# A change to a kernel

A Trainium2 kernel in Tile. Each change is traced through the code before it is run; then its result is given, and at the end why.

## The inputs

From the reference program:

~~~python
D_MODEL = 1024
BATCH = 1
SEQ = 256
DEPTH = 1
EPS = 1e-6
D_RNN = D_MODEL
RNN_BLOCKS = 8
RNN_BW = D_RNN // RNN_BLOCKS
CONV_W = 4
LRU_C = 8.0
N_HEADS = 8
HEAD_DIM = 128
D_ATT = N_HEADS * HEAD_DIM
MOBA_BLOCK = 256
MOBA_TOPK = 3
Q_CHUNK = 16
ROPE_DIMS = HEAD_DIM // 4
ROPE_THETA = 500000.0
N_BRANCH = 2
D_BRANCH = D_MODEL
D_IN = 2 * D_RNN + 3 * D_ATT + N_BRANCH * D_MODEL
N_EXPERTS = 32
TOP_K = 4
D_FF = D_MODEL
SWIGLU_LIMIT = 7.0
SWIGLU_ALPHA = 1.702
EXPERT_ROWS = 256
kernel_name = 'hybrid_rglru_moba_moe_adaln'
_drawn_inputs = setup_inputs
def setup_inputs(seed: int = 0) -> dict:
    key = jax.random.key(seed)
    ks = jax.random.split(key, 32)
    f32 = jnp.float32
    L = DEPTH
    def nrm(k, shape, scale):
        return jax.random.normal(k, shape, f32) * scale
    u = jax.random.uniform(ks[13], (L, D_RNN), f32, 0.9, 0.999)
    a0 = u ** (1.0 / LRU_C)
    return {
        'x': nrm(ks[0], (BATCH, SEQ, D_MODEL), 1.0),
        'c': nrm(ks[1], (BATCH, D_MODEL), 1.0),
        'positions': jnp.tile(jnp.arange(SEQ, dtype=jnp.int32)[None, :], (BATCH, 1)),
        'ada_w': nrm(ks[2], (L, D_MODEL, 6 * D_MODEL), 0.5 * D_MODEL ** -0.5),
        'ada_b': nrm(ks[3], (L, 6 * D_MODEL), 0.01),
        'norm1_g': 1.0 + nrm(ks[4], (L, D_MODEL), 0.02),
        'norm2_g': 1.0 + nrm(ks[5], (L, D_MODEL), 0.02),
        'w_in': nrm(ks[6], (L, D_MODEL, D_IN), D_MODEL ** -0.5),
        'conv_w': nrm(ks[7], (L, CONV_W, D_RNN), CONV_W ** -0.5),
        'conv_b': nrm(ks[8], (L, D_RNN), 0.01),
        'w_rg_a': nrm(ks[9], (L, RNN_BLOCKS, RNN_BW, RNN_BW), RNN_BW ** -0.5),
        'b_rg_a': nrm(ks[10], (L, D_RNN), 0.01),
        'w_rg_x': nrm(ks[11], (L, RNN_BLOCKS, RNN_BW, RNN_BW), RNN_BW ** -0.5),
        'b_rg_x': nrm(ks[12], (L, D_RNN), 0.01),
        'lru_lambda': jnp.log(a0) - jnp.log1p(-a0),
        'q_norm_g': 1.0 + nrm(ks[14], (L, HEAD_DIM), 0.02),
        'k_norm_g': 1.0 + nrm(ks[15], (L, HEAD_DIM), 0.02),
        'b_gate': nrm(ks[16], (L, N_BRANCH, D_MODEL), 0.01),
        'w_branch': nrm(ks[17], (L, N_BRANCH, D_BRANCH, D_MODEL), D_BRANCH ** -0.5),
        'w_out': nrm(ks[18], (L, D_MODEL, D_MODEL), D_MODEL ** -0.5),
        'w_router': nrm(ks[19], (L, D_MODEL, N_EXPERTS), D_MODEL ** -0.5),
        'b_router': nrm(ks[20], (L, N_EXPERTS), 0.01),
        'w_up': nrm(ks[21], (L, N_EXPERTS, D_MODEL, 2 * D_FF), D_MODEL ** -0.5),
        'b_up': nrm(ks[22], (L, N_EXPERTS, 2 * D_FF), 0.01),
        'w_down': nrm(ks[23], (L, N_EXPERTS, D_FF, D_MODEL), D_FF ** -0.5),
        'b_down': nrm(ks[24], (L, N_EXPERTS, D_MODEL), 0.01),
    }
def setup_inputs(seed=0):
    import zlib
    import numpy as np
    out = dict(_drawn_inputs(seed))
    spreads = {}
    factors = {'ada_b': 3.302,
     'norm1_g': 8.0,
     'norm2_g': 13.838,
     'conv_b': 5.976,
     'b_rg_a': 46.395,
     'b_rg_x': 40.402,
     'q_norm_g': 8.0,
     'k_norm_g': 8.0,
     'b_gate': 35.416,
     'b_router': 33.352,
     'b_up': 55.957,
     'b_down': 200.0}
    for name, (base, spread) in spreads.items():
        noise = np.random.default_rng([zlib.crc32(name.encode()), seed]).standard_normal(out[name].shape)
        drawn = base * np.exp(spread * noise) if base else spread * noise
        out[name] = __import__('jax').numpy.asarray(drawn.astype(out[name].dtype))
    for name, factor in factors.items():
        out[name] = (out[name] * factor).astype(out[name].dtype)
    return out
~~~

## The kernel

This version passes the check below. Parts that the changes do not touch are left out, as marked.

~~~python
from contextlib import ExitStack
import concourse.bass as bass
import concourse.tile as tile
from concourse import mybir
F32 = mybir.dt.float32
F32R = mybir.dt.float32r
BF16 = mybir.dt.bfloat16
I32 = mybir.dt.int32
AF = mybir.ActivationFunctionType
ALU = mybir.AluOpType
AX = mybir.AxisListType
ET = mybir.EngineType
PSUM = bass.MemoryType.PSUM
P = 128
D = 1024
S = 256
NT = S // P
KB = D // P
NH = 8
HD = 128
NE = 32
CAP = 64
# ... lines 23 to 25 left out
RING_A = 6
RING_C = 6
BOXES = 8
# ... lines 29 to 83 left out
class Estimate:
# ... lines 85 to 90 left out
    def add(self, name, dur):
# ... lines 92 to 97 left out
def body(ctx, tc, x, smalls, rowv, pos, ada, w_in, w_rg, w_br, w_out, w_router,
# ... lines 99 to 102 left out
    V, A = Timed(nc.vector, est, "dve"), Timed(nc.scalar, est, "act")
    G, T = Timed(nc.gpsimd, est, "pool"), Timed(nc.tensor, est, "pe")
    ctx.enter_context(tc.manual_schedule())
    const = ctx.enter_context(tc.tile_pool(name="const", bufs=1))
    ringA = ctx.enter_context(tc.tile_pool(name="ringA", bufs=1))
    def load(src, h, pool, tag="gran"):
        g = pool.tile([P, 2048], F32, tag=tag, name="gran")
        nc.sync.dma_start(g, src[:, 2048 * h:2048 * h + 2048])
        return g
    fl, fx, fps = (ExitStack() for _ in range(3))
    frX = ctx.enter_context(tc.tile_pool(name="frX", bufs=1))
# ... lines 114 to 122 left out
    nc.scalar.dma_start(rv, bass.AP(tensor=rowv.tensor, offset=rowv.offset, ap=[[0, P], [1, RVW]]))
# ... lines 124 to 129 left out
    G.iota(jp, pattern=[[1, P]], base=0, channel_multiplier=-1, allow_small_or_imprecise_dtypes=True)
    ident = const.tile([P, P], F32, name="ident")
    V.tensor_scalar(ident, jp, 0.0, None, op0=ALU.is_equal)
# ... lines 133 to 141 left out
    V.tensor_scalar(silc, silc, 0.5, None, op0=ALU.mult)
    silr = frC.tile([P, D], F32, name="silr")
    frL = fl.enter_context(tc.tile_pool(name="frL", bufs=1))
# ... lines 145 to 152 left out
    big = ctx.enter_context(tc.tile_pool(name="big", bufs=1, side="right", reuse_waits="tile"))
# ... lines 154 to 175 left out
        def grab(self, name, shape, dt=F32, pools=None):
# ... lines 177 to 211 left out
        at = max([t for t, s in S4.free if s[0] == i], default=0.0)
# ... lines 213 to 222 left out
    PM = Slots(*[(psf, f"mm_{i}") for i in range(4)])
    P1 = Slots(*[(psf, f"ps_{i}") for i in range(4)])
    T4, T1 = [P, 4, S], [P, 512]
    def acopy(o, i):
        A.activation(o, i, AF.Copy)
# ... lines 228 to 252 left out
    held, free_a = [], [f"g{i}" for i in range(RING_A)]
    for g in free_a:
        ringA.tile([P, 2048], F32, tag=g, name="gran")
# ... lines 256 to 285 left out
        if key in held:
# ... lines 287 to 326 left out
    h1h = big.tile([P, KB, S], F32R, tag="b0", name="h1h")
# ... lines 328 to 334 left out
        V.tensor_tensor(h1[k][1], hk, h1[k][0].bitcast(F32), op=ALU.subtract)
# ... lines 336 to 343 left out
        V.tensor_tensor(lo, piece, hi.bitcast(F32), op=ALU.subtract)
# ... lines 345 to 409 left out
        at, end = est.ready, 0.0
# ... lines 411 to 428 left out
        def __init__(self, key, kind, hl, ks=range(KB), end=None, need=None, pre=None, src=PM):
# ... lines 430 to 491 left out
    sel = const.tile([96, NE], BF16, name="sel")
    sel4 = frC.tile([P, NE], F32, name="sel4")
    iota = const.tile([P, CAP], F32, name="iota")
# ... lines 495 to 511 left out
        V.tensor_scalar(t2, t1, 2.0, None, op0=ALU.add)
        V.reciprocal(t2, t2)
        G.tensor_tensor(t1, t1, t2, op=ALU.mult)
        G.tensor_tensor(t2, t1, t1, op=ALU.mult)
# ... lines 516 to 519 left out
        G.tensor_tensor(sp2, sp2, t1, op=ALU.mult)
        G.tensor_scalar(sp2, sp2, 2.0, None, op0=ALU.mult)
        G.tensor_scalar(t0, t0, 0.0, None, op0=ALU.max)
        G.tensor_tensor(sp2, sp2, t0, op=ALU.add)
        G.tensor_scalar(spm4, sp2, -4.0, None, op0=ALU.mult)
        G.tensor_scalar(sp2, sp2, 2.0, None, op0=ALU.mult)
# ... lines 526 to 562 left out
        V.tensor_scalar(maskb, jp, 0.0, NEG, op0=ALU.is_gt, op1=ALU.mult)
        V.tensor_scalar(trib, jp, 0.0, None, op0=ALU.is_gt)
# ... lines 565 to 570 left out
        G.iota(iota, pattern=[[1, CAP]], base=1, channel_multiplier=0, allow_small_or_imprecise_dtypes=True)
# ... lines 572 to 574 left out
    def ada_cols(i):
        pool = i > 3
        for h in range(2):
# ... lines 578 to 582 left out
            for j in range(2):
# ... lines 584 to 591 left out
                else:
                    V.scalar_tensor_tensor(w[:, j, :], w[:, j, :], 1.0, silr, op0=ALU.mult, op1=ALU.mult,
                                           accum_out=mods[:, c + j:c + j + 1])
# ... lines 595 to 628 left out
    def rnn(g, grp):
# ... lines 630 to 647 left out
        for b in range(4):
# ... lines 649 to 651 left out
            T.matmul(pr[:, S:], wrg[g][:, 1, b, :], xc[:, b, :], start=False, stop=True, skip_group_check=True)
            yield "act"
            tha = yield from S2.take("tha", [P, S])
            A.activation(tha, pr[:, :S], AF.Tanh, scale=0.5, bias=hba[:, n:n + 1])
            yield "act"
            A.activation(thx[:, b, :], pr[:, S:], AF.Tanh, scale=0.5, bias=hbx[:, n:n + 1])
# ... lines 658 to 665 left out
        V.scalar_tensor_tensor(a_, a_, 1.0, s_, op0=ALU.add, op1=ALU.mult)
# ... lines 667 to 669 left out
        V.scalar_tensor_tensor(thx, thx, 1.0, xc, op0=ALU.add, op1=ALU.mult)
# ... lines 671 to 679 left out
    def rnn_tail(g):
        yield from wait("sqrt")
        a_, thx, s_ = hs[g]
        V.scalar_tensor_tensor(s_, a_, 1.0, s_, op0=ALU.add, op1=ALU.mult)
        V.memset(s_[:, :, 0:1], 1.0)
        yield "dve"
        V.scalar_tensor_tensor(thx, thx, 0.5, s_, op0=ALU.mult, op1=ALU.mult)
        yield "dve"
        for b in range(4):
            V.tensor_tensor_scan(s_[:, b, :], a_[:, b, :], thx[:, b, :], 0.0, op0=ALU.mult, op1=ALU.add)
# ... lines 690 to 693 left out
    def qk_norm(n, gname, dst, grp):
# ... lines 695 to 698 left out
        for t in range(NT):
            sq = frL.tile([P, 4, HD], BF16, tag="sq", name="sq", bufs=1)
            for j in range(4):
                A.activation(sq[:, j, :], pv[t][:, j, :], AF.Square, accum_out=ssq[:, t, j:j + 1])
            yield "act"
        for t in range(NT):
            rows.append((yield from S2.take("qrow", [P, 4, HD])))
# ... lines 706 to 708 left out
        for t in range(NT):
            V.tensor_tensor(rows[t], pv[t], rq[:, t, :].unsqueeze(2).to_broadcast([P, 4, HD]), op=ALU.mult)
# ... lines 711 to 715 left out
        for t in range(NT):
            ro = frL.tile([P, 2, 4, 2 * HALF], F32, tag="ro", name="ro", bufs=1)
            c2, s2 = (a[:, t] for a in turn[gname])
            G.tensor_tensor(ro[:, 0], rows[t][:, :, :2 * HALF],
                            c2.rearrange("p a b -> p (a b)").unsqueeze(1).to_broadcast([P, 4, 2 * HALF]), op=ALU.mult)
            for hf in range(2):
                G.tensor_tensor(ro[:, 1, :, hf * HALF:(hf + 1) * HALF], rows[t][:, :, (1 - hf) * HALF:(2 - hf) * HALF],
                                s2[:, hf, :].unsqueeze(1).to_broadcast([P, 4, HALF]), op=ALU.mult)
            G.tensor_tensor(rows[t][:, :, :2 * HALF], ro[:, 0], ro[:, 1], op=ALU.add)
            yield "pool"
        dst[n] = yield from S4.take("qk", T4, pools=QKV1 if n else QKV)
        for t in range(NT):
            tp = yield from P1.take("tp", T1)
            for j in range(4):
                T.transpose(tp[:, j * P:(j + 1) * P], rows[t][:, j, :], ident)
# ... lines 731 to 742 left out
    def attend(hp):
# ... lines 744 to 747 left out
        for t in range(NT):
            L = (t + 1) * P
            ps = yield from P1.take("sc", T1)
            for i in range(2):
                h = 2 * (hp % 2) + i
                T.matmul(ps[:, i * S:i * S + L], qT[n][:, h, t * P:(t + 1) * P], kT[n][:, h, :L],
                         start=i == 0, stop=False, skip_group_check=True)
                T.matmul(ps[:, i * S + t * P:i * S + L], identb, maskb, start=False, stop=True, skip_group_check=True)
            yield "dve"
            pr = yield from S2.take("prob", [P, 2, S])
            prs.append(pr)
# ... lines 759 to 763 left out
            for i in range(2):
                A.activation(pr[:, i, :L], sv[:, i, :], AF.Exp, bias=mx[:, i:i + 1], accum_out=sm_[:, i:i + 1])
# ... lines 766 to 773 left out
        for i in range(2):
            h = 2 * (hp % 2) + i
            tp = yield from P1.take("tp", T1)
            T.transpose(tp[:, :P], prs[0][:, i, :P], ident)
            T.transpose(tp[:, P:2 * P], prs[1][:, i, :P], ident)
            T.transpose(tp[:, 2 * P:3 * P], prs[1][:, i, P:], ident)
# ... lines 780 to 789 left out
            while ya[n] is None:
                yield "W"
            c = slice(h * P, (h + 1) * P)
            po = yield from P1.take("po", T1)
            T.matmul(po[:, :S], v_sb[n][:, 0, c], pT[:, :S], start=True, stop=False, skip_group_check=True)
            T.matmul(po[:, P:S], v_sb[n][:, 1, c], pT[:, S:], start=False, stop=True, skip_group_check=True)
# ... lines 796 to 798 left out
            copy(hi, po[:, :S])
            yield "dve"
            V.tensor_tensor(lo, po[:, :S], hi.bitcast(F32), op=ALU.subtract)
            P1.give(po)
# ... lines 803 to 808 left out
    def gelu_mul(g, grp):
# ... lines 810 to 812 left out
        tt = yield from S4.take("tt", T4, pools=(6, 7, frL, frX))
        A.activation(tt, gr_, AF.Square)
        yield "dve"
        A.activation(tt, tt, AF.Copy, scale=0.044715, bias=1.0)
        yield "dve"
        V.tensor_tensor(tt, tt, gr_, op=ALU.mult)
        yield "act"
        A.activation(tt, tt, AF.Tanh, scale=0.7978845608028654)
        yield "dve"
        V.scalar_tensor_tensor(tt, tt, 1.0, gr_, op0=ALU.add, op1=ALU.mult)
# ... lines 823 to 825 left out
        V.scalar_tensor_tensor(tt, tt, 0.5, hrnn[g], op0=ALU.mult, op1=ALU.mult)
# ... lines 827 to 830 left out
        acopy(hi, tt)
        yield "dve"
        V.tensor_tensor(lo, tt, hi.bitcast(F32), op=ALU.subtract)
        S4.give(tt)
# ... lines 835 to 837 left out
    g2b = const.tile([P, 2, 512], F32, name="g2b")
    bup = const.tile([96, 2 * D], BF16, name="bup")
    bdn = const.tile([96, D], BF16, name="bdn")
    S2_SPARE = 6
    def bias3(dst, src, n, *after):
        yield from wait(*after)
        c = n // NE
        while len(S2.free) < S2_SPARE:
            yield "W"
        b0_ = S2.grab("b0", T1)
        b0, bps = b0_[:n], [S2.grab("bp", T1, BF16) for _ in range(3)]
        G.dma_start(b0, src.rearrange("e (c j) -> (e c) j", j=512))
        yield 9.0
        for i in range(3):
            bp = bps[i][:n]
            V.tensor_copy(bp, b0)
            yield "dve"
            if i < 2:
                V.tensor_tensor(b0, b0, bp, op=ALU.subtract)
# ... lines 857 to 862 left out
    wr = frC.tile([P, KB, NE], F32, name="wr")
    crow = frC.tile([P, NE], F32, name="crow")
    def router_prep():
# ... lines 866 to 869 left out
        cb = [S2.grab("cb", [P, 4, P]) for _ in range(2)]
        for k in range(KB):
            G.tensor_copy(cb[k // 4][:, k % 4, :], shift(1, k).to_broadcast([P, P]))
        yield 9.0
        pc = yield from P1.take("rg", T1)
        for k in range(KB):
            T.matmul(pc[:, :NE], cb[k // 4][:, k % 4, :], wr[:, k, :], start=k == 0, stop=k == KB - 1)
        S2.give(*cb)
        yield "dve"
        V.tensor_tensor(crow, pc[:, :NE], rv[:, RV["brouter"][0]:RV["brouter"][1]], op=ALU.add)
        P1.give(pc)
        G.tensor_tensor(wr, wr, A2.unsqueeze(2).to_broadcast([P, KB, NE]), op=ALU.mult)
    def gates(br, g, grp):
        th = yield from S4.take("gate", T4, pools=GATE)
# ... lines 884 to 891 left out
    def zmul(br, g, grp):
        yield from wait(("th", br, g))
        th, m0 = ths[br, g], ths[0, g]
        for h in range(2):
            c = slice(2 * h, 2 * h + 2)
            pz = grp.ps[h].rearrange("p (b s) -> p b s", s=S)
            V.scalar_tensor_tensor(th[:, c], th[:, c], 1.0, pz, op0=ALU.add, op1=ALU.mult)
# ... lines 899 to 902 left out
            V.tensor_tensor(m0[:, c], m0[:, c], th[:, c], op=ALU.add)
            yield "act"
            if not h:
                yield from wait(("done", "b", 1))
                t = big.tile([P, 8, S], F32R, tag=f"b{2 + g}", name="halves")
# ... lines 908 to 911 left out
            V.scalar_tensor_tensor(ml[:, c], m0[:, c], 0.5, mh[:, c].bitcast(F32), op0=ALU.mult, op1=ALU.subtract)
# ... lines 913 to 918 left out
    def scale_out(n):
        yield from wait(("g1b", n))
        for k in range(KB):
# ... lines 922 to 943 left out
    X0 = Group(("i", 0), "t", h1, end=lambda grp: rnn(0, grp), need=lambda k: [("h1", k)], src=P1)
    X1 = Group(("i", 1), "t", h1, end=lambda grp: rnn(1, grp), need=lambda k: [("h1", k)], src=P1)
# ... lines 946 to 952 left out
    place = {c: n for n, c in enumerate(load_order)}
    def first_steps():
        nxt, t, steps = {g: 0 for g in SIDE}, 0.0, []
        while any(k < KB for k in nxt.values()):
# ... lines 957 to 959 left out
            g = min((g for g in nxt if nxt[g] < KB), key=lambda g: (at(g), SIDE.index(g)))
            t = at(g) + 1.35
            steps.append((start[g], nxt[g]))
# ... lines 963 to 966 left out
    first = first_steps()
    order = qk[0][2:] + gr_g + qk[1]
    for br in range(2):
        for g in range(2):
            order.append(Group(("i", 10 + 2 * br + g), "t", h1, end=lambda grp, br=br, g=g: gates(br, g, grp)))
        for g in range(2):
            order.append(Group(("b", 2 * br + g), "t", yparts(ya if br else yr), end=z_end(br, g),
                               need=(lambda k: [("ya", k)]) if br else (lambda k: [("yr", k // 4)])))
    order.sort(key=lambda g: later.index(g.key))
    BA = "i10 i11".split()
    est.ready = 0.0
    for i in range(4):
        spawn(ada_cols(i), i - 4)
    for i in range(4, 12):
        spawn(ada_cols(i), 1)
    spawn(prep(), 9)
    for n in range(2):
        if str(n) in SO:
            spawn(scale_out(n), 2)
    spawn(router_prep(), 20)
    for dst, src, n, after in ((bup, b_up, P, BA[0]), (bdn, b_down, 64, BA[1])):
        spawn(bias3(dst, src, n, ("done", after[0], int(after[1:]))), 20)
    for g in range(2):
        spawn(rnn_tail(g), 12 + g)
    spawn(sqrt_both(), 12)
# ... lines 992 to 1002 stand in the diff
        yv = Y[:, t, 512 * n:512 * n + 512]
        if str(n) not in SO:
            V.tensor_tensor(ps[t], ps[t], g1b[:, n, :], op=ALU.mult)
        V.tensor_tensor(yv, yv, ps[t], op=ALU.add)
    x2, r2b = [], const.tile([P, 3, NT], BF16, name="r2b")
    def move(eng, o, i):
        acopy(o, i) if eng is A else eng.tensor_copy(o, i)
    def x2_hi(t, h, xd, eng):
        c = slice(512 * h, 512 * h + 512)
        xd.append(S2.grab("xd", T1))
        move(eng, x2[0][:, t, c], Y[:, t, c])
    def x2_sub(t, h, xd, eng):
        c = slice(512 * h, 512 * h + 512)
        eng.tensor_tensor(xd[0], Y[:, t, c], x2[0][:, t, c], op=ALU.subtract)
    def x2_mid(t, h, xd, eng):
        move(eng, x2[1][:, t, 512 * h:512 * h + 512], xd[0])
    def x2_lo(t, h, xd, eng):
        c = slice(512 * h, 512 * h + 512)
        eng.tensor_tensor(x2[2][:, t, c], xd[0], x2[1][:, t, c], op=ALU.subtract)
        S2.give(xd[0])
    def wo_end(grp):
        yield from wait(("g1b", 0), ("g1b", 1))
        for t in range(NT):
            resid(0, t, grp.ps)
            grp.src.give(grp.ps[t])
            ready["r0", t] = est.ready
            yield "dve"
    nxt_src = [(w_up[e, j] if j < 4 else w_down[e, j - 4]) for e in range(NE) for j in range(6)]
    final, PIECES = [], [slice(*map(int, v.split("-"))) for v in "0-256 256-512".split()]
    slots, eg, free_box = [], [], [6, 1, 2, 3, 0, 7, 5, 4]
    turns = BOXES + RING_A + RING_C
    def load_to(n):
        for i in range(len(eg), min(n, 2 * len(nxt_src))):
            if i < 2 * len(nxt_src) - 2:
                eg.append(load(nxt_src[i // 2], i % 2, *slots[i % turns]))
            else:
                pool, tag = (*slots[i % turns], "gran")[:2]
                eg.append(pool.tile([P, 2048], F32, tag=tag, name="gran"))
            dma[0] = max(dma[0], clock["pe"] + 1.5) + 2.92
        if len(eg) == 2 * len(nxt_src) and not final:
            final.append(True)
            src = nxt_src[-1].rearrange("p (h i q d) -> p h i q d", h=2, i=2, q=2)
            for c in PIECES:
                for h in range(2):
                    nc.sync.dma_start(eg[h - 2].rearrange("p (i q d) -> p i q d", i=2, q=2)[:, :, :, c], src[:, h, :, :, c])
    FREE_AT = {0: [("done", *g.key) for g in order if g.hl is h1], 2: [("done", "o", 1)], 4: [("done", "b", 2), ("done", "b", 3)],
# ... lines 1049 to 1052 left out
    def advance():
        for i in list(free_box):
            if (not seq or dma[0] < clock["pe"] + LEAD) and box_free(i) and S4.drop(i):
                free_box.remove(i)
                slots.append((big, f"b{i}"))
                load_to(len(slots))
        while free_a and in_ring[0] > ring_size() and (not seq or dma[0] < clock["pe"] + LEAD):
            in_ring[0] -= 1
            slots.append((ringA, free_a.pop(0)))
            load_to(len(slots))
    in_ring = [RING_A]
    wo = [Group(("o", n), "r", lambda k: tuple(m[:, k % 4, :] for m in mix[k // 4]), end=wo_end if n == 0 else None,
                need=lambda k: [("mix", k // 4, k % 4 // 2)],
                pre=lambda k, n=n: [("so", n, k)] if str(n) in SO else [], src=P1 if n else PM) for n in range(2)]
    wo[1].late.append(None)
# ... lines 1068 to 1071 left out
    nmx = col(NT, "nmx", const)
    m8 = frC.tile([P, NT, 8], F32, name="m8")
    m8x = frC.tile([P, NT, 8], F32, name="m8x")
    mr = frC.tile([P, NT, NE], F32, name="mr")
    lgT = S2.grab("lgT", [P, NT, P])
    G.memset(m8x, 3e38)
    assert S4.drop(frX)
    x2.extend(frX.tile([P, NT, D], BF16, tag=f"x4_{i}", name="x2", bufs=1) for i in range(3))
    x1T = [S4.grab("x1T", T4, pools=(frL,)) for n in range(2)]
    pl = [P1.grab("pl", T1) for t in range(NT)]
    def turn_rows(n, t, tp):
        tp.append(PM.grab("tp", T1))
        yv = Y[:, t, 512 * n:512 * n + 512]
        for j in range(4):
            T.transpose(tp[0][:, j * P:(j + 1) * P], yv[:, j * P:(j + 1) * P], ident)
# ... lines 1087 to 1089 left out
    def squares(n, t, eng):
        sq = S2.grab("sq2", T1)
        yv = Y[:, t, 512 * n:512 * n + 512]
        if eng is A:
            A.activation(sq, yv, AF.Square, accum_out=ssn[:, t, n:n + 1])
        else:
            eng.scalar_tensor_tensor(sq, yv, 1.0, yv, op0=ALU.mult, op1=ALU.mult, accum_out=ssn[:, t, n:n + 1])
        S2.give(sq)
    def logits(n, t):
        for q in range(4):
            T.matmul(pl[t][32 * q:32 * q + 32, :P], wr[:, 4 * n + q, :], x1T[n][:, q, t * P:(t + 1) * P],
# ... lines 1101 to 1103 left out
    def turn_logits(t):
        T.matmul(pl[t][:, P:P + NE], lgT[:, t, :], sel4, start=True, stop=True, skip_group_check=True)
    def mean_rows(t):
        r = r2[:, t:t + 1]
        V.tensor_tensor(r, ssn[:, t, 0:1], ssn[:, t, 1:2], op=ALU.add)
        V.tensor_scalar(r, r, 1.0 / D, EPS, op0=ALU.mult, op1=ALU.add)
# ... lines 1110 to 1112 left out
    def pick(i, t):
        if i == 0:
            V.scalar_tensor_tensor(lg[:, t, :], pl[t][:, P:P + NE], r2[:, t:t + 1], crow, op0=ALU.mult, op1=ALU.add)
# ... lines 1116 to 1121 left out
        else:
            V.tensor_tensor(Mb[:, t, :], mr[:, t], lg[:, t, :], op=ALU.not_equal)
    pp = PM.grab("pp", T1)[:, :3 * NE].rearrange("p (a b) -> p a b", b=NE)
    oh0 = const.tile([P, NT, CAP], BF16, name="oh0")
    def resid1(t):
        resid(1, t, wo[1].ps)
        wo[1].src.give(wo[1].ps[t])
    def places(t):
        for r in range(t, 3):
            T.matmul(pp[:, r, :], trib if r == t else onesb, Mb[:, t, :], start=t == r == 0, stop=t == 1 and r == 2,
                     skip_group_check=True)
    r2d = col(NT, "r2d")
    def split_scales():
        G.tensor_copy(r2b[:, 0, :], r2)
        G.tensor_tensor(r2d, r2, r2b[:, 0, :], op=ALU.subtract)
        G.tensor_copy(r2b[:, 1, :], r2d)
        G.tensor_tensor(r2b[:, 2, :], r2d, r2b[:, 1, :], op=ALU.subtract)
    def first_places():
        V.scalar_tensor_tensor(posn, pp[:, :NT, :], 1.0, Mb, op0=ALU.add, op1=ALU.mult)
        for t in range(NT):
            V.tensor_scalar(oh0[:, t, :], iota, posn[:, t, 0:1], None, op0=ALU.is_equal)
    tasks = {}
    LOW = [(("pool", 1.1),), (("pool", 1.1),)]
    def task(key, deps, fn, *engs):
        tasks[key] = deps, fn, engs
    for i, args in enumerate(wo[1].late[1:]):
        task(("o", i), [("o", i - 1)] * (i > 0), lambda _, args=args: rstep(*args), ("pe", 0.64))
    for t in range(NT):
        task(("r", 1, t), [("o", 3)] * t, lambda _, t=t: resid1(t), ("dve", 0.73 if "1" in SO else 1.33))
        for n in range(2):
            tp, xd, r = [], [], [("r", n, t)]
            task(("T", n, t), r, lambda _, tp=tp, n=n, t=t: turn_rows(n, t, tp), ("pe", 0.43))
            task(("X", n, t), [("T", n, t)], lambda e, tp=tp, n=n, t=t: take_rows(n, t, tp, e), ("act", 0.48), ("dve", 0.6))
            task(("L", n, t), [("X", n, t)] + [("L", 0, t)] * n, lambda _, n=n, t=t: logits(n, t), ("pe", 0.29))
            task(("sq", n, t), r, lambda e, n=n, t=t: squares(n, t, e), ("act", 0.61), ("dve", 0.65))
            task(("hi", n, t), r, lambda e, xd=xd, n=n, t=t: x2_hi(t, n, xd, e), ("act", 0.52), ("dve", 0.33))
            task(("sub", n, t), [("hi", n, t)], lambda e, xd=xd, n=n, t=t: x2_sub(t, n, xd, e), ("dve", 0.6), *LOW[n])
            task(("mid", n, t), [("sub", n, t)], lambda e, xd=xd, n=n, t=t: x2_mid(t, n, xd, e), ("act", 0.52), ("dve", 0.33))
            task(("lo", n, t), [("mid", n, t)], lambda e, xd=xd, n=n, t=t: x2_lo(t, n, xd, e), ("dve", 0.6), *LOW[n])
        task(("ms", t), [("sq", 0, t), ("sq", 1, t)], lambda _, t=t: mean_rows(t), ("dve", 0.27))
        task(("rs", t), [("ms", t)], lambda _, t=t: scale_rows(t), ("pool", 0.47))
        task(("lc", t), [("L", 1, t)], lambda e, t=t: copy_logits(t, e), ("act", 0.16), ("dve", 0.2))
        task(("lt", t), [("lc", t)], lambda _, t=t: turn_logits(t), ("pe", 0.15))
        for i, dur in enumerate((0.16, 0.10, 0.07, 0.11, 0.10)):
# ... lines 1166 to 1172 stand in the diff
    for key in reversed(list(tasks)):
        tail[key] = min(d for _, d in tasks[key][2]) + 0.13 + max([tail[k] for k in tail if key in tasks[k][0]], default=0.0)
    LAZY = 0.4
    ends = {("r", 0, t): ready["r0", t] for t in range(NT)}
    at = dict(clock)
    objs = {"dve": V, "act": A, "pool": G, "pe": T}
    while len(ends) < len(tasks) + NT:
        best = None
        for key, (deps, fn, engs) in tasks.items():
            if key in ends or any(d not in ends for d in deps):
                continue
            when = max([0.0] + [ends[d] + 0.13 for d in deps])
            end, start, eng = min((max(at[e], when) + d, max(at[e], when), e) for e, d in engs)
            if best is None or start - LAZY * tail[key] < best[0]:
                best = start - LAZY * tail[key], key, eng, end
# ... lines 1188 to 1194 stand in the diff
    fl.close()
    fx.close()
    ringC = ctx.enter_context(tc.tile_pool(name="ringC", bufs=1, side="right", reuse_waits="tile"))
    assert len(eg) == BOXES + RING_A
    for i in reversed(range(RING_C)):
        slots.insert(BOXES + RING_A, (ringC, f"c{i}"))
        ringC.tile([P, 2048], F32, tag=f"c{i}", name="gran")
# ... lines 1202 to 1219 stand in the diff
        oh = al(wk, [P, NT, P], BF16, "oh")[:, :, :n]
        for t in range(NT):
            for i, (e, off) in enumerate(pairs):
# ... lines 1223 to 1230 stand in the diff
            for t in range(NT):
                T.matmul(pr, r2b[:, i, t:t + 1].to_broadcast([P, P]), oh[:, t, :], start=i == 0 and t == 0,
# ... lines 1233 to 1239 stand in the diff
                k = 4 * hh + j
                for i in range(3):
                    for t in range(NT):
                        T.matmul(pg[:, j, :n], x2[i][:, t, k * P:(k + 1) * P], oh[:, t, :],
                                 start=j == 0 and i == 0 and t == 0, stop=i == 2 and t == NT - 1, skip_group_check=True)
            V.tensor_tensor(pg[:, :, :n], pg[:, :, :n], rs.unsqueeze(1).to_broadcast([P, 4, n]), op=ALU.mult)
            for j in range(4):
                k = 4 * hh + j
                if j % 2:
                    V.tensor_scalar(xT[:, k, :], pg[:, j, :n], A2[:, k:k + 1], shift(1, k), op0=ALU.mult, op1=ALU.add)
                else:
                    A.activation(xT[:, k, :], pg[:, j, :n], AF.Identity, scale=A2[:, k:k + 1], bias=shift(1, k))
        return xT
    def swiglu(ac, gl, n):
        gm = al(wk, [P, 256], F32, "gm")[:, :n]
        V.tensor_scalar(gm, gl[:, :n], 7.0, None, op0=ALU.min)
        V.tensor_scalar(ac, gl[:, n:2 * n], 7.0, -7.0, op0=ALU.min, op1=ALU.max)
# ... lines 1257 to 1266 stand in the diff
                return src[:, base + q * 512:base + (q + 1) * 512]
            v = src[:, base + (q // 2) * 512:base + (q // 2 + 1) * 512].rearrange("p (a c) -> p a c", a=2)
            return v[:, :, (q % 2) * P:(q % 2 + 1) * P]
        def outp(q):
            o = pu[w * q:w * q + w, :nn]
            return o if ng == 2 else o.rearrange("p (a c) -> p a c", a=2)
        for q in range(ng):
            T.matmul(outp(q), selb, cols(bup, p * D, q), start=True, stop=False, skip_group_check=True,
                     tile_position=(0, w * q))
        for k in range(KB):
            if k == 5 and early is not None:
                early()
            for q in range(ng):
                T.matmul(outp(q), xT[:, k, c0:c0 + w], cols(wu[4 * p + k // 2], (k % 2) * D, q),
                         start=False, stop=k == KB - 1, skip_group_check=True, tile_position=(0, w * q))
# ... lines 1282 to 1295 stand in the diff
            for i, f in enumerate((e, e + 1, e)):
# ... lines 1297 to 1307 stand in the diff
    def act_T(ac, w):
        ng = P // w
        pt_ = bank("tt")
        nj = 2 if ng == 2 else 1
        for j in range(nj):
            T.transpose(pt_[:, j * P:(j + 1) * P], ac[:, j * P:(j + 1) * P], ident)
        aT = al(wk, [P, 4, CAP], F32, "aT", 2)
        if ng == 2:
            acopy(aT.rearrange("p (h j) s -> p h j s", h=2), pt_[:, :256].rearrange("p (j h s) -> p h j s", j=2, h=2))
        else:
            acopy(aT[:, :, :w], pt_[:, :P].rearrange("p (q s) -> p q s", q=4))
        return aT
    def down_parts(pds, w, odd):
        n = D * w // P
        return [(pds[q] if w == CAP else pds[0], (q + odd) % (P // w) * w, slice(q * n, q * n + n)) for q in range(P // w)]
    def down(pds, aT, wdp, w, p, odd=0, ks=range(4), cs=slice(0, 512)):
        for i in ks:
            for pd, r, c in down_parts(pds, w, odd):
                n = min(D * w // P, cs.stop) - cs.start
                T.matmul(pd[r:r + w, cs.start:cs.start + n], aT[:, i, :w],
# ... lines 1328 to 1334 stand in the diff
    def scatter(og, i, ds, c):
        for t in range(NT):
            sc = bank(f"sc{t}")[:, :c.stop - c.start]
            T.matmul(sc, og[:, 2 * i + t, :], ds, start=True, stop=True)
            yv = Y[:, t, c]
            V.tensor_tensor(yv, yv, sc, op=ALU.add)
    def scaled(pds, q):
# ... lines 1342 to 1383 stand in the diff
    pend, pds = None, None
    def finish(q):
        scatter(pend[0], q, pend[2], slice(512 * q, 512 * q + 512))
    for e in range(NE):
        odd, last = e % 2, e == NE - 1
        c0 = 0 if odd or e == 0 else CAP
        b0 = 12 * e
        wu, wd = eg[b0:b0 + 8], (eg[b0 + 8:b0 + 10], eg[b0 + 10:b0 + 12])
        acs, aTs = [], []
        for p in range(2):
            acs.append(al(wk, [P, 256], F32, "ac", 2))
            up(e, xT, c0, wu, CAP, p, acs[p], finish if pend else None,
               (lambda: aTs.append(act_T(acs[0], CAP))) if p else None)
            if pend and p == 0:
# ... lines 1398 to 1407 stand in the diff
            window = slots_of_pair(e - 1)
        if last:
            break
        down(pds, aTs[0], wd[0], CAP, 0, odd)
        aT1 = act_T(acs[1], CAP)
        if not odd:
            xT = gather(*onehot([(e + 1, 0), (e + 2, 0)] if e + 2 < NE else [(e + 1, 0)], CAP))
# ... lines 1415 to 1421 stand in the diff
    down(pds, aTs[0], wd[0], CAP, 0, odd, range(2, 4))
    ds = al(wk, [P, KB, P], F32, "xT").rearrange("p (q a) s -> p q (a s)", q=2)
    def finish_cols(c):
        for t in range(NT):
            sc = bank(f"sc{t}").rearrange("p (q a) -> p q a", q=2)[:, :, :c.stop - c.start]
            for q in range(2):
                T.matmul(sc[:, q], og[:, 2 * q + t, :], ds[:, q, c], start=q == 0, stop=q == 1, skip_group_check=True)
            yv = Y[:, t, :].rearrange("p (q a) -> p q a", q=2)[:, :, c]
            V.tensor_tensor(yv, yv, sc, op=ALU.add)
            nc.sync.dma_start(out[t * P:(t + 1) * P, :].rearrange("p (q a) -> p q a", q=2)[:, :, c], yv)
    for n, c in enumerate(PIECES):
        down(pds, aT1, wd[1], CAP, 1, odd, cs=c)
        for q in range(2):
            V.tensor_tensor(ds[:, q, c], pds[q][:, c], g2b[:, q, c], op=ALU.mult)
        if n:
            finish_cols(PIECES[n - 1])
    finish_cols(PIECES[-1])
def layout(i):
    import numpy as np
    def a(n):
        return np.ascontiguousarray(i[n])
    def colv(v):
        return v.reshape(-1, P).T
    ab = a("ada_b")[0].reshape(6, D)
    abp = ab.reshape(6, KB, P)
    abp = np.concatenate([np.stack([abp[[0, 1]], abp[[3, 4]]]).transpose(0, 2, 1, 3).reshape(-1), abp[[2, 5]].reshape(-1)])
# ... lines 1448 to 1457 left out
    w_in = a("w_in")[0].reshape(KB, P, 14, 512).transpose(2, 1, 0, 3).reshape(14, P, 4096)
    w_in = w_in[[0, 1, 4, 5, 6, 7, 8, 9, 2, 3, 10, 11, 12, 13]]
    w_rg = np.stack([a("w_rg_a")[0], a("w_rg_x")[0]]).reshape(2, 2, 4, P, P).transpose(1, 3, 0, 2, 4)
    w_br = a("w_branch")[0].reshape(2, KB, P, 2, 512).transpose(0, 3, 2, 1, 4).reshape(4, P, 4096)
    w_out = a("w_out")[0].reshape(KB, P, 2, 512).transpose(2, 1, 0, 3).reshape(2, P, 4096)
    w_router = a("w_router")[0].reshape(KB, P, NE).transpose(1, 0, 2)
    wu = a("w_up")[0].reshape(NE, 2, 4, P, 2, 2, 2, 256)
    wu = wu.transpose(0, 5, 1, 3, 2, 6, 4, 7).reshape(NE, 4, P, 4096)
    bu = a("b_up")[0].reshape(NE, 2, 2, 2, 256).transpose(0, 2, 3, 1, 4).reshape(NE, 2 * D)
    wd = a("w_down")[0].reshape(NE, 2, 4, P, D).transpose(0, 1, 3, 2, 4).reshape(NE, 2, P, 4096)
    return {
        "x": a("x")[0], "smalls": sm, "rowv": rowv, "pos": a("positions")[0].reshape(NT, P).T, "ada": ada,
        "w_in": w_in, "w_rg": w_rg, "w_br": w_br, "w_out": w_out, "w_router": w_router,
        "w_up": wu, "b_up": bu, "w_down": wd, "b_down": a("b_down")[0],
    }
def kernel(**inputs):
# ... lines 1474 to 1478 left out
    for name, v in layout(inputs).items():
        v = np.ascontiguousarray(v)
        arrays[f"in_{name}"] = v
        args[name] = nc.dram_tensor(f"in_{name}", v.shape, mybir.dt.from_np(v.dtype), kind="ExternalInput").ap()
    args["out"] = nc.dram_tensor("out", (S, D), F32, kind="ExternalOutput").ap()
# ... lines 1484 to 1486 left out
    return r.results[0]["out"].reshape(1, S, D)
~~~

## The check

Each version is built for the chip and then run in the instruction-level simulator with its race detector on. The run must end, and the outputs must be finite and agree with the reference within bounds. A version can fail by a data race, a semaphore race, a deadlock, NaN or inf, wrong values, a read of memory that it has not written, or a refusal by the build. The simulator fills memory that was never written with NaN and refuses most reads of bytes that still belong to an earlier tile. Tile gives a tile its slot at its first write; tiles of one tag take their slots in the order in which the code first writes them, while other ready work may be reordered; a deadlock over slots is found when the kernel is built. The race detector takes semaphore waits and drains, with what follows from them, as order. Queue order serves between TensorE's matmuls and transposes, except in the row-tile case below; on another engine it does not order a compute instruction's write after an earlier compute instruction's read, whatever the distance. It also counts as data races, when nothing orders them, two engines on one PSUM bank and 32-partition quadrant, reads included; two matmuls from different row tiles of one tiling mode into one bank and quadrant; and two Pool instructions in which different Q7 cores both read or both write the same 16 partitions, the cores being counted from each operand's start partition. A wait on an engine's compute instruction covers its earlier compute instructions. Most reads of SBUF or PSUM bytes last written under another tensor's name are refused, padding included.

## Change 1, to the kernel above

~~~diff
--- before.py
+++ after.py
@@ -992,11 +992,10 @@
     Y = x_sb
     ssn = frC.tile([P, NT, 2], F32, name="ssn")
     gate = const.tile([P, NT, NE], F32, name="gate")
-    Mk = const.tile([P, NT, NE], F32, name="Mk")
     Mb = const.tile([P, NT, NE], BF16, name="Mb")
     posn = const.tile([P, NT, NE], F32, name="posn")
     gsum = col(NT, "gsum", const)
-    cnt = const.tile([1, NE], I32, name="cnt")
+    cnt = const.tile([P, NE], F32, name="cnt")
     r2 = col(NT, "r2", const)
     lg = frC.tile([P, NT, NE], F32, name="lg")
     def resid(n, t, ps):
@@ -1166,7 +1165,7 @@
             task(("pick", i, t), [("pick", i - 1, t)] if i else [("lt", t), ("rs", t)], lambda _, i=i, t=t: pick(i, t), ("dve", dur))
         task(("pp", t), [("pick", 4, t)] + [("pp", 0)] * t, lambda _, t=t: places(t), ("pe", 0.08))
     task("r2b", [("rs", 0), ("rs", 1)], lambda _: split_scales(), ("pool", 0.8))
-    task("cnt", [("pp", 1)], lambda _: acopy(cnt, pp[0:1, 2, :]), ("act", 0.1))
+    task("cnt", [("pp", 1)], lambda _: acopy(cnt, pp[:, 2, :]), ("act", 0.1))
     task("posn", [("pp", 1)], lambda _: first_places(), ("dve", 0.6))
     task("end", ["posn", "cnt", "r2b"] + [("lo", n, t) for n in range(2) for t in range(NT)], lambda _: None, ("pe", 1.0))
     tail = {}
@@ -1188,7 +1187,6 @@
         _, key, eng, end = best
         at[eng] = ends[key] = end
         tasks[key][1](objs[eng])
-    V.tensor_copy(Mk, Mb)
     V.tensor_scalar(nmx, m8[:, :, 0], -1.0, None, op0=ALU.mult)
     G.tensor_copy(gate, lg)
     fps.close()
@@ -1202,18 +1200,15 @@
     wk = ctx.enter_context(tc.tile_pool(name="wk", bufs=1, reuse_waits="tile"))
     pse = ctx.enter_context(tc.tile_pool(name="pse", bufs=1, space=PSUM))
     load_to(turns)
-    SUB = 32
+    MORE_AT = 16
     cache = [None]
-    def al(pool, shape, dt, tag, bufs=1, key=None):
+    def al(pool, shape, dt, tag, bufs=1):
         if cache[0] is None:
             return pool.tile(shape, dt, tag=tag, name=tag, bufs=bufs)
-        key = key or tag
-        if key not in cache[0]:
-            cache[0][key] = pool.tile(shape, dt, tag=tag, name=tag, bufs=bufs)
-        return cache[0][key]
+        if tag not in cache[0]:
+            cache[0][tag] = pool.tile(shape, dt, tag=tag, name=tag, bufs=bufs)
+        return cache[0][tag]
     def bank(key):
-        if cache[0] is not None:
-            key = {"tt": "ga1", "dn": "ga0", "up1": "ga1", "sc0": "up0", "sc1": "ga1"}.get(key, key)
         return al(pse, [P, 512], F32, *{"tt": ("tt", 2), "sc0": ("ga0",), "sc1": ("ga1",)}.get(key, (key,)))
     def onehot(pairs, w):
         n = w * len(pairs)
@@ -1223,8 +1218,6 @@
                 V.tensor_scalar(oh[:, t, i * w:(i + 1) * w], iota[:, :w], float(off), posn[:, t, e:e + 1],
                                 op0=ALU.add, op1=ALU.is_equal)
         return oh, n
-    def spare(a, b):
-        return al(wk, [P, 512], F32, "ds")[:, :a * b].rearrange("p (a b) -> p a b", a=a)
     def gather(oh, n):
         pr = bank("tt")[:, :n]
         for i in range(3):
@@ -1233,7 +1226,7 @@
                          stop=i == 2 and t == NT - 1)
         rs = al(wk, [P, 256], F32, "gm")[:, :n]
         acopy(rs, pr)
-        xT = al(wk, [P, KB, P], F32, "xT")[:, :, :n] if n > SUB else spare(KB, n)
+        xT = al(wk, [P, KB, P], F32, "xT")[:, :, :n]
         for hh in range(2):
             pg = bank(f"ga{hh}").rearrange("p (a b) -> p a b", b=P)
             for j in range(4):
@@ -1257,10 +1250,12 @@
         A.activation(gl[:, :n], gm, AF.Sigmoid, scale=1.702)
         V.scalar_tensor_tensor(ac, ac, 1.0, gm, op0=ALU.add, op1=ALU.mult)
         V.tensor_tensor(ac, ac, gl[:, :n], op=ALU.mult)
+    def bias_row(e):
+        return sel[:, e:e + 1] if isinstance(e, int) else e
     def up(e, xT, c0, wu, w, p, ac, mid=None, early=None):
         ng = P // w
         nn = D // ng
-        selb = sel[:, e:e + 1].to_broadcast([96, w])
+        selb = bias_row(e).to_broadcast([96, w])
         pu = bank(f"up{p}")
         def cols(src, base, q):
             if ng == 2:
@@ -1282,14 +1277,6 @@
         if mid is not None:
             mid(p)
         swiglu(ac, pu, nn // 2)
-    def slots_of(e, off):
-        pg = al(wk, [P, NT, 224], F32, "pg")
-        G.memset(pg, 0.0)
-        for t in range(NT):
-            o = pg[:, t, P - SUB:P]
-            V.tensor_scalar(o, iota[:, :SUB], float(off), posn[:, t, e:e + 1], op0=ALU.add, op1=ALU.is_equal)
-            V.tensor_scalar(o, o, gate[:, t, e:e + 1], None, op0=ALU.mult)
-        return lambda q, t: pg[:, t, P - SUB - SUB * q:2 * P - SUB - SUB * q]
     def slots_of_pair(e):
         pg = al(wk, [P, NT, 224], F32, "pg")
         for t in range(NT):
@@ -1297,11 +1284,11 @@
                 V.tensor_scalar(pg[:, t, CAP * i:CAP * i + CAP], iota, posn[:, t, f:f + 1], gate[:, t, f:f + 1],
                                 op0=ALU.is_equal, op1=ALU.mult)
         return lambda q, t: pg[:, t, CAP * q:CAP * q + P]
-    def scat_mats(window, h=0):
+    def scat_mats(window):
         po = bank("tt").rearrange("p (a b) -> p a b", b=P)
         for i in range(2):
             for t in range(NT):
-                T.transpose(po[:, 2 * i + t, :], window(2 * h + i, t), ident)
+                T.transpose(po[:, 2 * i + t, :], window(i, t), ident)
         og = al(wk, [P, 4, P], F32, "og")
         acopy(og, po)
         return og
@@ -1328,7 +1315,7 @@
                          wdp[i // 2][:, i % 2 * D + c.start + cs.start:i % 2 * D + c.start + cs.start + n],
                          start=False, stop=p == 1 and i == 3, skip_group_check=True, tile_position=(0, r))
     def down_bias(e, pds, w, odd=0):
-        selb = sel[:, e:e + 1].to_broadcast([96, w])
+        selb = bias_row(e).to_broadcast([96, w])
         for pd, r, c in down_parts(pds, w, odd):
             T.matmul(pd[r:r + w, :D * w // P], selb, bdn[:, c], start=True, stop=False, skip_group_check=True,
                      tile_position=(0, r))
@@ -1342,42 +1329,100 @@
         ds = al(wk, [P, 512], F32, "ds")
         V.tensor_tensor(ds, pds[q], g2b[:, q, :], op=ALU.mult)
         return ds
-    engs = [ET.PE, ET.DVE, ET.Activation, ET.Pool]
-    def beyond(e, c, wu, wd):
-        x_ = gather(*onehot([(e, CAP + SUB * c)], SUB))
+    LISTED, MAX_MORE = 3 * NE, (4 * S - 1) // CAP
+    turn_no = wk.tile([P, LISTED], BF16, name="turn_no")
+    more_of = wk.tile([1, 16], I32, name="more_of")
+    n_more = wk.tile([1, 1], I32, name="n_more")
+    def list_more():
+        li = al(wk, [P, 4, P], F32, "og")[:, :, :LISTED]
+        one, tmp, turns_, flags = (li[:, i, :] for i in range(4))
+        other = al(wk, [P, 2, P], F32, "pg")[:, :, :LISTED]
+        of_expert, skipped = (other[:, i, :] for i in range(2))
+        G.memset(one, 1.0)
+        G.iota(of_expert, pattern=[[0, 3], [1, NE]], base=0, channel_multiplier=0, allow_small_or_imprecise_dtypes=True)
+        G.iota(skipped, pattern=[[CAP, 3], [0, NE]], base=CAP, channel_multiplier=0, allow_small_or_imprecise_dtypes=True)
+        for m in range(3):
+            c = slice(m * NE, (m + 1) * NE)
+            V.tensor_tensor(flags[:, c], cnt, skipped[:, c], op=ALU.is_gt)
+        V.tensor_tensor_scan(turns_, one, flags, 0.0, op0=ALU.mult, op1=ALU.add)
+        V.tensor_copy(n_more, turns_[0:1, LISTED - 1:LISTED])
+        V.tensor_tensor(turn_no, turns_, flags, op=ALU.mult)
+        ids = al(wk, [P, 16], F32, "ids")
+        V.memset(ids[0:1, :], 0.0)
+        for j in range(MAX_MORE):
+            V.scalar_tensor_tensor(tmp[0:1, :], turn_no[0:1, :], float(j + 1), of_expert[0:1, :], op0=ALU.is_equal,
+                                   op1=ALU.mult, accum_out=ids[0:1, j:j + 1])
+        V.tensor_copy(more_of, ids[0:1, :])
+    def place_more(j):
+        li = al(wk, [P, 4, P], F32, "og")[:, :, :LISTED]
+        mine, tmp, skipped = (li[:, i, :] for i in range(3))
+        G.iota(skipped, pattern=[[CAP, 3], [0, NE]], base=CAP, channel_multiplier=0, allow_small_or_imprecise_dtypes=True)
+        cols = al(wk, [P, 16], F32, "ids")
+        V.tensor_scalar(mine, turn_no, float(j + 1), None, op0=ALU.is_equal)
+        V.scalar_tensor_tensor(tmp, mine, 1.0, skipped, op0=ALU.mult, op1=ALU.mult, accum_out=cols[:, 0:1])
+        for m in (1, 2):
+            V.tensor_tensor(mine[:, :NE], mine[:, :NE], mine[:, m * NE:(m + 1) * NE], op=ALU.add)
+        for t in range(NT):
+            V.scalar_tensor_tensor(tmp[:, :NE], mine[:, :NE], 1.0, posn[:, t, :], op0=ALU.mult, op1=ALU.mult,
+                                   accum_out=cols[:, 2 + t:3 + t])
+            V.tensor_scalar(cols[:, 2 + t:3 + t], cols[:, 2 + t:3 + t], cols[:, 0:1], None, op0=ALU.subtract)
+            V.scalar_tensor_tensor(tmp[:, :NE], mine[:, :NE], 1.0, gate[:, t, :], op0=ALU.mult, op1=ALU.mult,
+                                   accum_out=cols[:, 4 + t:5 + t])
+        V.scalar_tensor_tensor(tmp[:96, :NE], mine[:96, :NE], 1.0, sel, op0=ALU.mult, op1=ALU.mult,
+                               accum_out=cols[:96, 6:7])
+        row = al(wk, [96, 1], BF16, "row")
+        V.tensor_copy(row, cols[:96, 6:7])
+        return cols, row
+    def one_more(j):
+        e = nc.values_load(more_of[0:1, j:j + 1], engines=[ET.SP], min_val=0, max_val=NE - 1)
+        w = []
+        for n in range(12):
+            pool, tag = (*slots[(len(eg) + n) % turns], "gran")[:2]
+            w.append(al(pool, [P, 2048], F32, tag))
+            src, i = (w_up, n // 2) if n < 8 else (w_down, n // 2 - 4)
+            src = src[bass.ds(e, 1), i].rearrange("a p c -> (a p) c")
+            nc.sync.dma_start(w[n], src[:, 2048 * (n % 2):2048 * (n % 2) + 2048])
+        cols, row = place_more(j)
+        oh = al(wk, [P, NT, P], BF16, "oh")[:, :, :CAP]
+        for t in range(NT):
+            V.tensor_scalar(oh[:, t, :], iota, cols[:, 2 + t:3 + t], None, op0=ALU.is_equal)
+        x_ = gather(oh, CAP)
         og = al(wk, [P, 4, P], F32, "og")
-        acs = [og[:, p, :] for p in range(2)]
+        acs = [og[:, 2 * p:2 * p + 2, :].rearrange("p a b -> p (a b)") for p in range(2)]
         for p in range(2):
-            up(e, x_, 0, wu, SUB, p, acs[p])
-        window = slots_of(e, CAP + SUB * c)
-        pd = bank("dn")
-        down_bias(e, [pd], SUB)
+            up(row, x_, 0, w[:8], CAP, p, acs[p])
+        pds = [al(pse, [P, 512], F32, f"dn{q}") for q in range(2)]
+        down_bias(row, pds, CAP)
         for p in range(2):
-            down([pd], act_T(acs[p], SUB), wd[p], SUB, p)
-        ds = al(wk, [P, 512], F32, "ds")[:, :256]
-        for q in range(4):
-            r = slice(SUB * q, SUB * q + SUB)
-            V.tensor_tensor(ds[r], pd[r, :256], g2b[r, q // 2, q % 2 * 256:q % 2 * 256 + 256], op=ALU.mult)
-        for h in range(2):
-            og = scat_mats(window, h)
-            for i in range(2):
-                q = 2 * h + i
-                scatter(og, i, ds, slice(256 * q, 256 * q + 256))
-    def over(e, wu, wd):
-        cv = nc.values_load(cnt[0:1, e:e + 1], engines=engs, min_val=0, max_val=S)
-        def level(c):
-            with tc.If(cv > CAP + SUB * c):
-                beyond(e, c, wu, wd)
-                if CAP + SUB * (c + 1) < S:
-                    level(c + 1)
+            down(pds, act_T(acs[p], CAP), (w[8:10], w[10:12])[p], CAP, p)
+        pg = al(wk, [P, NT, 224], F32, "pg")
+        V.memset(pg, 0.0)
+        for t in range(NT):
+            for i in (0, 2):
+                V.tensor_scalar(pg[:, t, CAP * i:CAP * i + CAP], iota, cols[:, 2 + t:3 + t], cols[:, 4 + t:5 + t],
+                                op0=ALU.is_equal, op1=ALU.mult)
+        og = scat_mats(lambda q, t: pg[:, t, CAP * q:CAP * q + P])
+        for q in range(2):
+            r, rest = slice(CAP * q, CAP * q + CAP), slice(CAP - CAP * q, P - CAP * q)
+            ds = al(wk, [P, 512], F32, "ds")
+            V.tensor_tensor(ds[r], pds[q][r], g2b[r, q, :], op=ALU.mult)
+            V.memset(ds[rest], 0.0)
+            scatter(og, q, ds, slice(512 * q, 512 * q + 512))
+    def all_more():
+        n = nc.values_load(n_more[0:1, 0:1], engines=[ET.PE, ET.DVE, ET.Activation, ET.Pool, ET.SP], min_val=0,
+                           max_val=MAX_MORE)
+        def level(j):
+            with tc.If(n > j):
+                one_more(j)
+                if j + 1 < MAX_MORE:
+                    level(j + 1)
         cache[0] = {}
         level(0)
         cache[0] = None
-    over(0, eg[:8], (eg[8:10], eg[10:12]))
     xT = gather(oh0, CAP)
     for t in range(NT):
         A.activation(gate[:, t, :], gate[:, t, :], AF.Exp, bias=nmx[:, t:t + 1])
-    G.tensor_tensor(gate, gate, Mk, op=ALU.mult)
+    G.tensor_tensor(gate, gate, Mb, op=ALU.mult)
     V.tensor_reduce(gsum, gate, axis=AX.X, op=ALU.add)
     V.reciprocal(gsum, gsum)
     G.tensor_tensor(gate, gate, gsum.unsqueeze(2).to_broadcast([P, NT, NE]), op=ALU.mult)
@@ -1398,10 +1443,14 @@
                 pend[2] = scaled(pds, 1)
             if e == 0:
                 load_to(4 * p + 4 + turns)
+        if e == 0:
+            list_more()
+        if e == MORE_AT:
+            assert len(eg) == b0 + turns - 4
+            all_more()
         if not odd:
             pds = [al(pse, [P, 512], F32, f"dn{q}") for q in range(2)]
         if e:
-            over(e, wu, wd)
             load_to(b0 + 8 + turns)
         down_bias(e, pds, CAP, odd)
         if odd:
@@ -1415,7 +1464,7 @@
         else:
             og = scat_mats(window)
         down(pds, aT1, wd[1], CAP, 1, odd)
-        load_to(b0 + 12 + turns)
+        load_to(b0 + 12 + turns - (4 if e + 1 == MORE_AT else 0))
         pend = [og, pds, scaled(pds, 0)] if odd else None
     down(pds, aTs[0], wd[0], CAP, 0, odd, range(2))
     aT1, og = act_T(acs[1], CAP), scat_mats(window)
~~~

### Trace

1. The diff, hunk by hunk.
 - `Mk` goes and `cnt` becomes a [P, NE] F32 tile.
 - Task "cnt" copies `pp[:, 2, :]`, and the copy into `Mk` goes.
 - `SUB`, the key remapping in `bank`, `spare` and `slots_of` go. `al` now caches by tag.
 - `bias_row` lets `up` and `down_bias` take a column tile. `scat_mats` loses `h`.
 - `beyond`/`over` become `list_more`, `place_more`, `one_more` and `all_more`, with new wk tiles `turn_no`, `more_of`, `n_more`, `ids`, `row`.
 - The gate product uses `Mb`.
 - `list_more` runs at e=0 and `all_more` at e=16. One `load_to` is cut by 4 at e=15.

2. `cnt`. `places` runs r=0,1,2 for t=0 and r=1,2 for t=1. Region r=2 always takes `onesb`, start is set only at t=r=0, and stop at t=1, r=2. Every output is `pp[:, r, :]`, all 128 partitions, so the wider ACT read finds written PSUM, and each partition holds the full count. The task still depends on ("pp", 1). `first_places` reads the same bank on DVE. Tile serializes accesses of two engines to one bank of a tensor, so those reads are ordered.

3. `Mk` removed. Its one printed reader becomes `G.tensor_tensor(gate, gate, Mb, ...)`. Mb is SBUF BF16, written by pick 4 for both t. It holds 0 or 1, so the product is exact, and GpSimd touches no PSUM here.

4. `list_more`, by hand. LISTED=96 and MAX_MORE=1023//64=15. `li` is a [P,4,96] view of tag "og", and `other` a view of tag "pg". `one`, `of_expert` and `skipped` are written whole by Pool. The three slices of `flags` cover 0–32, 32–64 and 64–96, testing cnt > 64, 128, 192. The scan is state*1+flag, so `turns_` is a running count. Is a region read unwritten? `tmp[0:1, :]` is only an output, and `ids[0:1, :]` is memset before `accum_out` and the copy to `more_of`. All closed. The iota pattern gives 3·32=96 elements, matching 96 columns. The output view is flat while the pattern has two dimensions; the counts agree, but the Trainium skill does not say whether the shapes must.

5. Can there be more than 15 turns? Total rows are 4·256=1024. A turn m of an expert needs more than 64m rows there, so 15 turns need over 960 rows and 16 would need over 1024. `ids` has 16 columns. `turn_no` in BF16 holds at most 15, which is exact. Each j+1 matches one entry or none, so `more_of` lies in 0..31 and `n_more` in 0..15, inside both `values_load` bounds.

6. Tags at e=0. `list_more` follows both `up` calls. "og" and "pg" are next taken at e=1 (`scat_mats`, `slots_of_pair`), after the last readers of `li` and `other` in program order. No wait cycle forms.

7. Weight slots at e=16, b0=192. At e=15 the first load goes to 180+8+20=208 and the last to 180+12+20−4=208, so len(eg)=208 and the assertion 192+20−4 holds. `one_more` takes slots (208+n)%20 = 8..19, whose previous owners are eg[188..199]. eg[188..191] are e=15's down weights, and eg[192..199] are e=16's `wu`, read by `up` before the call. eg[200..203], needed by `down` afterwards, sit in slots 0..3 and stay untouched. Afterwards `load_to(220)` takes slots 8..19 again. Does a box tag collide with a cached work tag? The box tags are b, g or c plus a digit; "gm", "ga0", "og" differ.

8. DMA sources. n=0..7 gives w_up[e, n//2], half n%2, and n=8..11 gives w_down[e, 0..1], in the order of `nxt_src`. `up` reads `wu[4*p+k//2]` and `down` reads pairs (8,9) and (10,11), which agrees. The value `e` is loaded only on SP, and only `nc.sync` uses it; `n` is loaded on all five engines, SP included, so each engine with work inside can branch.

9. PSUM. Tags tt(2), ga0, ga1, up0, up1, dn0, dn1 make 8 banks. Are the old `pds` still live at `all_more`? `pend[2] = scaled(pds, 1)` ran at p=0 of e=16, and the new `pds` are taken after the call. `finish` used ga0 and ga1 inside `up`. Inside the block the cached "tt" serves pr, `act_T` and po one after another, and each is copied out before the next write.

10. Work tiles in the block. xT of e=15/16 has its last read in `up` at e=16, and the next gather comes later. Held over the call are `aTs[0]` and `acs[1]`. "aT" has two slots and the block takes the other one. `acs` in the block are views of "og", so the two live "ac" slots are spared. "og" serves `place_more`, then acs, then `scat_mats`; act_T(acs[1]) precedes the last. All three uses share one tile name.

11. `place_more`, a middle case: expert 5, second extra turn. `mine` is one-hot at index 37, cols[:,0]=128, and after folding `mine[:, 5]`=1. cols[:,2+t]=posn−128: tokens 129..192 map to 1..64, and others are non-positive or above 64. iota starts at 1, so the match is right. Column 6 over 96 partitions is sel[:, 5], so `row` equals the BF16 selector. The accumulators are F32; the paired inputs start at partition 0.

12. Matmuls and scatter. `up` with w=64 writes partitions 0–63 and 64–127 by column tiles. `down_parts` with odd=0 gives pds[0] rows 0–63 and pds[1] rows 64–127. `ds[r]` reads just those, and `ds[rest]` is memset, so the 128-row contraction meets no unwritten byte. `pg` is memset whole, then 0–64 and 128–192 are filled; window q=0 is columns 0–128 and q=1 is 64–192, putting slots in rows 0–63 and 64–127. The product agrees with `ds`.

13. The cached w tiles at turn j=1 are overwritten by DMA while turn 0's matmuls read them. They are the same tile objects, so Tile's tracked write-after-read supplies the wait. Pool instructions here all start at partition 0, so cores keep their partitions.

14. Space. wk gains about 192+64+32+64+32=384 bytes per partition and const loses 256 for Mk. Growth is about 128 bytes; the total cannot be formed from the printed lines.

15. Weighing. No certain fault was found. The riskiest new access is the dynamic weight DMA into ring slots 8..19, closed by `assert len(eg) == b0 + turns - 4` and by the earlier `up` calls. Remaining doubt lies in DMAs under nested `tc.If`, register use over 15 levels, and the small growth in space. The forecast is a pass.

Verdict before the run: it passes the check (chance of passing: 75 in 100).

### Result

The version passed the check. It also gave the right result on a Trainium2 chip.

## Why change 1 passed

A near version deadlocked:

~~~text
DeadlockException: Deadlock detected!
Tile aT_6498 (needed by I-6316, BassTileConditionalBlock from kernel.py::1405) is waiting for a slot of tag 'aT' (without tag= or offset=, a tile's tag is its name) of pool 'wk' (bufs=2); only 1 of that tag's slots is held (by aT_6282), but this control-flow block can't start until as many are free as its body uses.
If the tiles on a line above must be live at the same time, raise bufs= for their tag or give some of them another tag.
  line 1521, in kernel: with tile.TileContext(nc) as tc, ExitStack() as ctx:
~~~

From that version to this one:

~~~diff
--- before.py
+++ after.py
@@ -1202,6 +1202,11 @@
     load_to(turns)
     MORE_AT = 16
+    cache = [None]
     def al(pool, shape, dt, tag, bufs=1):
-        return pool.tile(shape, dt, tag=tag, name=tag, bufs=bufs)
+        if cache[0] is None:
+            return pool.tile(shape, dt, tag=tag, name=tag, bufs=bufs)
+        if tag not in cache[0]:
+            cache[0][tag] = pool.tile(shape, dt, tag=tag, name=tag, bufs=bufs)
+        return cache[0][tag]
     def bank(key):
         return al(pse, [P, 512], F32, *{"tt": ("tt", 2), "sc0": ("ga0",), "sc1": ("ga1",)}.get(key, (key,)))
@@ -1371,6 +1376,11 @@
     def one_more(j):
         e = nc.values_load(more_of[0:1, j:j + 1], engines=[ET.SP], min_val=0, max_val=NE - 1)
-        w = [load(src[bass.ds(e, 1), i].rearrange("a p c -> (a p) c"), h, *slots[(len(eg) + 2 * n + h) % turns])
-             for n, (src, i) in enumerate([(w_up, i) for i in range(4)] + [(w_down, i) for i in range(2)]) for h in range(2)]
+        w = []
+        for n in range(12):
+            pool, tag = (*slots[(len(eg) + n) % turns], "gran")[:2]
+            w.append(al(pool, [P, 2048], F32, tag))
+            src, i = (w_up, n // 2) if n < 8 else (w_down, n // 2 - 4)
+            src = src[bass.ds(e, 1), i].rearrange("a p c -> (a p) c")
+            nc.sync.dma_start(w[n], src[:, 2048 * (n % 2):2048 * (n % 2) + 2048])
         cols, row = place_more(j)
         oh = al(wk, [P, NT, P], BF16, "oh")[:, :, :CAP]
@@ -1407,5 +1417,7 @@
                 if j + 1 < MAX_MORE:
                     level(j + 1)
+        cache[0] = {}
         level(0)
+        cache[0] = None
     xT = gather(oh0, CAP)
     for t in range(NT):
~~~

The place where this could most easily break is the tag `aT` while `all_more()` runs at e = 16. `early` has already made `aTs[0] = act_T(acs[0], CAP)`, and its reader, `down(pds, aTs[0], ...)`, stands after the call. So one of the two slots of `al(wk, [P, 4, CAP], F32, "aT", 2)` stays held across the whole block.

The rule comes from the message: a control-flow block "can't start until as many are free as its body uses". One `one_more` calls `act_T` twice, and the levels nest up to 15 deep. In the near version `al` made a new tile at each call, so one level alone uses two `aT` tiles while only one slot is free. The holder `aT_6282` is likely `aTs[0]`. It cannot be released, because its reader comes after the block.

The passing version sets `cache[0] = {}` before `level(0)`, and `al` then returns `cache[0][tag]`. All levels share one `aT` tile, the block needs one slot, and one is free. Within a level each use is ordered through that one tile: `down` reads it before the next `acopy` overwrites it. `cache[0] = None` restores fresh tiles afterwards.

The near version was refused while being built, so nothing of it reached a chip.

The trace in hindsight. The forecast was right. Step 10 decided it: "'aT' has two slots and the block takes the other one". It did not state the rule that a block waits for all the slots its body uses, nor that uncached calls would ask for two, so the closing is right but thin.

Step 10 has false words: "the two live 'ac' slots". Only one is live, since `early` transposed `acs[0]` before the call and only `acs[1]` is read later.

Step 15 put the greatest risk on the weight slots 8 to 19; the near run broke on `aT`.

The result settles these doubts left in steps 4, 14 and 15 for this version: the iota shape, the space, and the registers under nested `tc.If`. Step 14 rested on left-out lines.

To carry over. When a change puts code into a Tile conditional block, count per tag the slots its whole body uses, nested levels included, against the slots not held by other tiles, which the body does not use, that are read after the block.
